# A change to a kernel

A Trainium2 kernel in raw Bass. Each change is traced through the code before it is run; then its result is given, and at the end why.

## The inputs

From the reference program:

~~~python
D_MODEL = 1024
BATCH = 1
SEQ = 256
DEPTH = 2
N_META = 16
D_ATTN = 512
D_REC = 512
D_MIX = D_ATTN + D_REC
ATTN_HEADS = 4
ATTN_HEAD_DIM = 64
V_HEAD_DIM = 2 * ATTN_HEAD_DIM
ROPE_DIM = ATTN_HEAD_DIM // 4
ROPE_THETA = 500000.0
REC_BLOCKS = 8
REC_BLOCK_DIM = D_REC // REC_BLOCKS
CONV_WIDTH = 4
LRU_C = 8.0
D_FF = -(-8 * D_MODEL // (3 * 256)) * 256
Q_BLOCK = 128
EPS = 1e-6
N_IN = 3 * D_ATTN + 2 * D_REC
GRID_W = 64
CTX_LEN = 256
NEG_INF = -1e30
MIX_WIDTH = D_MODEL
A_GROUPS = 4
A_CHUNK = 128
A_WIDTH = MIX_WIDTH // 2
A_GDIM = A_WIDTH // A_GROUPS
B_HEADS = 8
B_WIDTH = MIX_WIDTH - A_WIDTH
B_HDIM = B_WIDTH // B_HEADS
NA_ROWS = 8
NA_COLS = 16
NA_QCB = NA_COLS
NA_KCB = 2 * NA_COLS
C_HEADS = 16
C_KV_HEADS = 4
C_HDIM = D_MODEL // C_HEADS
C_QBLOCK = 128
ROPE_THETA_2 = 10000.0
D_FF_2 = 2816
CONV_W = 3
N_EVEN = (DEPTH + 1) // 2
N_ODD = DEPTH // 2
IN_AB = 2 * A_WIDTH + 3 * B_WIDTH
IN_C = (C_HEADS + 2 * C_KV_HEADS) * C_HDIM
_drawn_inputs = setup_inputs
def setup_inputs(seed=0):
    out = dict(first_inputs(seed))
    for name, value in second_inputs(seed + 1).items():
        if name != "x":
            out[name + "_2"] = value
    return out
def setup_inputs(seed=0):
    import zlib
    import numpy as np
    out = dict(_drawn_inputs(seed))
    spreads = {}
    factors = {'q_norm_g': 5.636,
     'k_norm_g': 4.985,
     'lambda_q2': 4.035,
     'subln_g': 3.866,
     'b_rg': 8.0,
     'b_ig': 8.0,
     'rec_norm_g': 3.589,
     'norm_ffn_g': 3.559,
     'a_b_s_2': 46.448,
     'a_v_g_2': 64.0,
     'b_rpb_2': 64.0,
     'c_q_g_2': 64.0,
     'c_k_g_2': 64.0,
     'conv_b_2': 52.867,
     'ctx_2': 3.201,
     'c_ctx_2': 3.305,
     'b_ada_2': 8.0,
     'norm_g_2': 6.278}
    for name, (base, spread) in spreads.items():
        noise = np.random.default_rng([zlib.crc32(name.encode()), seed]).standard_normal(out[name].shape)
        drawn = base * np.exp(spread * noise) if base else spread * noise
        out[name] = __import__('jax').numpy.asarray(drawn.astype(out[name].dtype))
    for name, factor in factors.items():
        out[name] = (out[name] * factor).astype(out[name].dtype)
    return out
~~~

## The kernel

This version passes the check below. Parts that the changes do not touch are left out, as marked.

~~~python
import math
from contextlib import ExitStack
import numpy as np
import concourse.bass as bass
from concourse import mybir
F32 = mybir.dt.float32
F32R = mybir.dt.float32r
ACT = mybir.ActivationFunctionType
ALU = mybir.AluOpType
AX_X = mybir.AxisListType.X
P = 128
D = 1024
KD = D // P
META = 16
SEQ = 256
CTX = 256
T1 = META + SEQ
T2 = SEQ + CTX
FF = 2816
FT = FF // P
FH = FT // 2
EPS = 1e-6
UNITS, UNIT = 4, KD * P
RAW = 4
CH = 2048
# ... lines 26 to 48 left out
    cols = (t % 64).astype(np.float32)[:, None] * inv
# ... lines 50 to 54 left out
    ident = np.eye(P, dtype=np.float32)
    ones = np.ones((P, P), np.float32)
    bones = np.kron(np.eye(2, dtype=np.float32), np.ones((64, 64), np.float32))
    spread = np.zeros((P, P), np.float32)
# ... lines 59 to 92 left out
LAM_COLS = 2 * 4 * 64
def program(nc, hT, ctxT, params, lamv, wgate, wsb, rpb, c_both, c_first, c_second,
            w_in1, w_out1, w_gu1, w_dn1, w_ada, w_in2, w_out2, w_qkv, w_outc, w_up2, w_dn2, out):
    ctx = ExitStack()
    with ctx:
        def sb(name, cols, dt=F32):
            return ctx.enter_context(nc.sbuf_tensor(name, [P, cols], dt))
        sems = {}
        def S(name):
            if name not in sems:
                sems[name] = ctx.enter_context(nc.semaphore(name))
            return sems[name]
        TH = T1 + CTX
# ... lines 106 to 108 left out
        raw = sb("raw", RAW * CH)
# ... lines 110 to 125 stand in the diff
        AH_t = sb("AH_t", FH * 512, F32R)
        AL_t = sb("AL_t", FH * 512, F32R)
        PA = ctx.enter_context(nc.psum_tensor("PA", [P, 4, 512], F32))
        PB = ctx.enter_context(nc.psum_tensor("PB", [P, 4, 512], F32))
        def tiles(t, start, n, width):
            return t[:, start:start + n * width].rearrange("p (n w) -> p n w", w=width)
        H = tiles(H_t, 0, KD, TH)
        XH, XL = tiles(XH_t, 0, KD, 512), tiles(XL_t, 0, KD, 512)
        XHf = tiles(XH_t.bitcast(F32), 0, KD, 512)
        RAWV = tiles(raw, 0, RAW, CH)
        WHf = WH_t.bitcast(F32)
        AH, AL = tiles(AH_t, 0, FH, 512), tiles(AL_t, 0, FH, 512)
# ... lines 138 to 144 stand in the diff
        eps = small[:, 0:1]
        nlam = small[:, 1:3]
        gsub = small[:, 3:5]
        nls = small[:, 5:13]
        pls = small[:, 13:21]
# ... lines 150 to 152 left out
        lsum = small[:, 33:37]
        cqg8 = small[:, 37:38]
# ... lines 155 to 157 left out
        A_MIX, G_MIX, A_FFN, G_FFN = range(4)
        total = {}
        def take(key, n):
            base = total.get(key, 0)
# ... lines 162 to 176 stand in the diff
                self.t0 = take("tile", n * self.tps)
                self.u0 = take("unit", n * self.tps * self.units)
                self.a0 = take("of_act", {"copy": n * self.outs, "glu": n}.get(kind, 0))
                self.d0 = take("of_dve", {"add": n * self.outs, "glu": n, "conv": n * self.outs}.get(kind, 0))
                self.h0 = take("hid", n if kind in ("glu", "conv") else 0)
                self.c0 = take("conv", n if kind == "conv" else 0)
                self.next = None
# ... lines 184 to 192 stand in the diff
                r, part = self.chunk(s, q)
                return 2 * (r // RAW) + (part + 1 if self.units == 1 else 2) + i * 2
            def place(self, s, q):
                return (self.u0 + (self.tps * s + q) * self.units) % UNITS * UNIT
# ... lines 197 to 214 left out
                        return rows
# ... lines 216 to 223 stand in the diff
        H2 = H[:, :, META:TH]
        prj1 = tiles(big, 0, 20, T1)
        prj2 = tiles(big, 0, 20, 512)
        lins = []
        def linear(*a, **k):
            L = Linear(*a, **k)
            if lins:
                lins[-1].next = L
# ... lines 232 to 237 stand in the diff
                self.index = take("n_sum", 1)
                self.q0 = take("n_sq", KD)
                self.a0 = take("n_acc", KD - 1)
                self.r0 = take("n_rt", 1)
                self.x0 = take("n_xn", KD)
                self.h0 = take("n_hi", KD * len(groups) if kind == "pre" else 0)
                self.xr0 = take("x_ready", KD * len(groups) if kind == "pre" else 0)
                self.p0 = take("post", KD if kind == "post" else 0)
                self.stat = None
# ... lines 247 to 262 stand in the diff
            return lambda k: ("x_ready", n.value("x_ready", k))
        def all_ready():
            v = total["x_ready"]
            return lambda k: ("x_ready", v)
# ... lines 267 to 272 left out
        writers = []
# ... lines 274 to 291 stand in the diff
            both = [(0, SEQ, (l, 0, A_MIX), (0, 0)), (SEQ, T2, (l, 1, A_MIX), (0, 1))]
# ... lines 293 to 295 left out
            if l == 0:
                plan.append(("linear", linear("copy", w_in2, 10, T2, XV, rdy, dst=prj2)))
                plan.append(("mix2", 0))
                mixed = lambda k: ("g_ready", k + 1) if k < 4 else ("a_low", 4 * (k - 3))
            else:
                plan.append(("linear", linear("copy", w_qkv, 4, SEQ, XV, rdy, dst=prj2)))
# ... lines 302 to 326 stand in the diff
        conv = [[tmp[:, F0 + (2 * j + x) * 512:F0 + (2 * j + x + 1) * 512] for x in range(2)] for j in range(2)]
# ... lines 328 to 331 left out
        def av(l, v, n0, n):
            return tiles(ada, l * 96, 48, 2)[:, n0:n0 + n, v]
        def shiftc(l, shift, k):
            return av(l, shift[1], shift[0] + k, 1)
        GR = 4 * T1
# ... lines 337 to 352 left out
        m1_AT = [tmp[:, 1536 + j * 384:1536 + (j + 1) * 384] for j in range(2)]
# ... lines 354 to 360 stand in the diff
        tail_mask = cphase[:, M0:M0 + T1]
# ... lines 362 to 390 left out
        m3_RHf = [AL_t.bitcast(F32)[:, 4352 + g * SEQ:4352 + (g + 1) * SEQ] for g in range(3)]
# ... lines 392 to 399 stand in the diff
                        body(i, s)
            else:
                groups = 0
            for s in range(groups * step, n):
                body(0, s)
        def first(i, s, n):
# ... lines 406 to 425 stand in the diff
                slot = r % RAW
# ... lines 427 to 465 stand in the diff
                    pe.wait_ge(S("of_dve"), L.d0)
                T, (hi, lo) = L.T, L.rhs
                def body(i, s):
                    for oo in range(L.outs):
# ... lines 470 to 481 left out
                        for n in range(L.kt):
# ... lines 483 to 487 left out
                            for m, (W, X) in enumerate(((WH_t, hi), (WH_t, lo), (WL_t, hi))):
                                mm = pe.matmul(PA[:, o % 4, 0:T], W[:, c:c + P], X[:, k, 0:T],
                                               start=(n == 0 and m == 0), stop=(n == L.kt - 1 and m == 2))
# ... lines 491 to 510 stand in the diff
                    pe.wait_ge(S("n_rt"), n.r0)
                pe.matmul(PB[:, 0, 0:n.T], ones, acc[:, 0:n.T], start=True, stop=True).then_inc(S("n_sum"), 1)
# ... lines 513 to 710 left out
            def mix3_pe(before):
# ... lines 712 to 755 left out
                def value(v, kb):
# ... lines 757 to 765 stand in the diff
                    linear_pe(x)
# ... lines 767 to 772 stand in the diff
# ... lines 773 to 776 left out
        def _(dve):
            count = [0]
            def link(ins):
                count[0] += 1
                ins.then_inc(S("dve_chain"), 1)
                dve.wait_ge(S("dve_chain"), count[0])
            def split_lo(L, i, s, q):
                r, part = L.chunk(s, q)
                w = L.place(s, q)
                dve.wait_ge(S("w_hi"), L.tile(i, s, q))
                dve.tensor_tensor(WL_t[:, w:w + L.cols], RAWV[:, r % RAW, part * UNIT:part * UNIT + L.cols],
                                  WHf[:, w:w + L.cols], ALU.subtract).then_inc(raw_done[r % RAW], L.units)
# ... lines 789 to 795 left out
            def linear_dve(L):
# ... lines 797 to 801 left out
                def body(i, s):
                    todo = L.freed(i, s)
                    def splits(q):
                        for x in todo[q]:
                            split_lo(*x)
                    if L.kind == "add":
                        for q in range(L.outs):
                            dve.wait_ge(S("out_ready"), L.tile(i, s, q))
# ... lines 810 to 829 left out
                        dve.wait_ge(S("out_ready"), L.tile(i, s, 1))
# ... lines 831 to 835 left out
                    elif L.kind == "conv":
# ... lines 837 to 846 left out
                        for x in range(2):
# ... lines 848 to 850 left out
                            dve.scalar_tensor_tensor(c[:, :, 0:SEQ - 1], ps[:, :, 1:SEQ], tap(o, 2), c[:, :, 0:SEQ - 1],
                                                     ALU.mult, ALU.add).then_inc(S("of_dve"), 1)
# ... lines 853 to 855 left out
# ... lines 856 to 868 stand in the diff
                T = n.T
# ... lines 870 to 877 stand in the diff
                        dve.wait_ge(S(done), n.value(done, k - 4))
                    for a, b, gain, _ in n.groups:
                        g = pcol(gain, k) if isinstance(gain[0], str) else modc(*gain, k)
                        ins = dve.scalar_tensor_tensor(xnb[k % 4][:, a:b], n.src[:, k, a:b], g, rt[:, a:b],
                                                       ALU.mult, ALU.mult)
                    ins.then_inc(S("n_xn"), 1)
                def low(k):
                    for g, (a, b, _, shift) in enumerate(n.groups):
# ... lines 886 to 888 left out
                        else:
                            ins = dve.scalar_tensor_tensor(XL[:, k, a:b], xnb[k % 4][:, a:b], shiftc(n.l, shift, k),
                                                           XHf[:, k, a:b], ALU.add, ALU.subtract)
                        ins.then_inc(S("x_ready"), 1)
                def update(k):
                    dve.wait_ge(S("n_xn"), n.value("n_xn", k))
                    dve.tensor_tensor(H2[:, k, 0:T], H2[:, k, 0:T], xnb[k % 4][:, 0:T], ALU.add).then_inc(S("post"), 1)
                lag = 1 if n.kind == "post" or len(n.groups) == 2 else 2
                for k in range(KD + lag):
                    if k < KD:
# ... lines 899 to 961 stand in the diff
                if stage == 0:
                    dve.wait_ge(S("wg_hi"), l + 1)
                    dve.tensor_tensor(wgl_t, wg_raw, wgh_f, ALU.subtract).then_inc(S("wg_lo"), 1)
# ... lines 965 to 1178 left out
            for what, x in plan:
                if what == "linear":
# ... lines 1181 to 1190 stand in the diff
                    mix3_dve()
        @block.scalar
        def _(act):
            count = [0]
            def link(ins):
                count[0] += 1
                ins.then_inc(S("act_chain"), 1)
                act.wait_ge(S("act_chain"), count[0])
            def split_hi(L, i, s, q):
                r, part = L.chunk(s, q)
                w = L.place(s, q)
                act.wait_ge(raw_loaded[r % RAW], 16 * (r // RAW + 1) + i * 16)
                act.activation(WH_t[:, w:w + L.cols], RAWV[:, r % RAW, part * UNIT:part * UNIT + L.cols],
# ... lines 1204 to 1210 stand in the diff
                        act.wait_ge(S("n_sum"), n.index)
                    dst = acc
# ... lines 1213 to 1217 left out
            def linear_act(L):
# ... lines 1219 to 1221 left out
                def body(i, s):
                    todo = L.freed(i, s)
                    def done(q):
                        act.wait_ge(S("out_ready"), L.tile(i, s, q))
                    def splits(q):
                        for x in todo[q]:
                            split_hi(*x)
# ... lines 1229 to 1255 left out
                    elif L.kind == "conv":
                        if not first(i, s, 2) or L.tile0:
                            act.wait_ge(S("hid"), L.h0 + s - 1 + i * st)
                        for x in range(2):
# ... lines 1260 to 1262 left out
                            act.activation(conv[s % 2][x][:, 0:T], PA[:, o % 4, 0:T], ACT.Identity,
                                           bias=biasv(L.layer)[:, bass.ds(c, 1)],
                                           scale=tapv(L.layer, 1)[:, bass.ds(c, 1)]).then_inc(S("conv_mid"), 1)
# ... lines 1266 to 1268 left out
                        act.activation(g, g, ACT.Silu).then_inc(S("conv_silu"), 1)
# ... lines 1270 to 1293 stand in the diff
                T = n.T
# ... lines 1295 to 1303 stand in the diff
                            act.wait_ge(S("post"), n.value("post", k))
                            square(n.stat, k, H2[:, k, 0:n.stat.T])
                    return
                for k in range(KD):
                    act.wait_ge(S("n_xn"), n.value("n_xn", k))
                    for a, b, _, shift in n.groups:
                        x = xnb[k % 4][:, a:b]
                        if shift is None:
                            ins = act.activation(XH[:, k, a:b], x, ACT.Copy)
# ... lines 1313 to 1331 stand in the diff
                    act.activation(wgh_t, wg_raw, ACT.Copy).then_inc(S("wg_hi"), 1)
                elif stage == 1:
                    act.wait_ge(S("of_act"), L.a0 + 4)
                    for i in range(4):
                        ins = act.activation(XC[:, i, :], XR[:, i, :], ACT.Identity, bias=pcol(("cb", l), i),
                                             scale=pcol(("cw", l), 12 + i))
                    ins.then_inc(S("lr_c"), 1)
                elif stage == 3:
                    act.wait_ge(S("lr_xc"), l + 1)
                    act.activation(XCH, XC, ACT.Copy).then_inc(S("lr_xh"), 1)
                    act.wait_ge(S("of_act"), L.a0 + 8)
                    act.activation(GA, GA, ACT.Gelu_apprx_tanh)
                elif stage in (4, 5):
                    act.wait_ge(S("lr_g"), 2 * l + stage - 3)
                    for i in (2 * stage - 8, 2 * stage - 7):
                        act.activation(RG[:, i, :], PB[:, i % 2 * 2, 0:T1], ACT.Sigmoid, bias=pcol(("brg", l), i))
                        last = act.activation(IG[:, i, :], PB[:, i % 2 * 2 + 1, 0:T1], ACT.Sigmoid,
# ... lines 1349 to 1509 left out
            for idx, (what, x) in enumerate(plan):
                if what == "linear":
                    linear_act(x)
# ... lines 1513 to 1518 stand in the diff
                    mix2_act(before)
# ... lines 1520 to 1543 left out
def kernel(**inputs):
# ... lines 1545 to 1569 left out
    put("cqg", np.tile(i["c_q_g_2"][0], 2)[:, None])
# ... lines 1571 to 1583 left out
    arrays = {
# ... lines 1585 to 1593 left out
        "w_in1": np.stack([tiles_of(w_in[l], 0, KD, 2) for l in range(2)]),
# ... lines 1595 to 1601 stand in the diff
        "w_outc": tiles_of(wo, 0, KD, 2),
        "w_up2": np.stack([tiles_of(pairs(i["w_up_2"][l]), 0, KD, 2) for l in range(2)]),
# ... lines 1604 to 1615 left out
~~~

## The check

Each version is built for the chip and then run in the instruction-level simulator with its race detector on. The run must end, and the outputs must be finite and agree with the reference within bounds. A version can fail by a data race, a semaphore race, a deadlock, NaN or inf, wrong values, a read of memory that it has not written, or a refusal by the build. The simulator fills memory that was never written with NaN and refuses most reads of bytes that still belong to an earlier tile.

## Change 1, to the kernel above

~~~diff
--- before.py
+++ after.py
@@ -110,16 +110,15 @@
         WH_t = sb("WH_t", 2 * CH, F32R)
         WL_t = sb("WL_t", 2 * CH, F32R)
         Y = sb("Y", 4096)
-        tmp = sb("tmp", 5184)
-        cboth = sb("cboth", 512)
+        tmp = sb("tmp", 5120)
+        cboth = sb("cboth", 384)
         cphase = sb("cphase", 2048)
         par = sb("par", NPARAM)
         small = sb("small", 64)
         ada = sb("ada", 2 * 96)
         mod = sb("mod", 2 * 2 * 40)
-        sc = sb("sc", 64)
-        cvec_t = sb("cvec_t", 16)
-        cpart_t = sb("cpart_t", 4 * KD, F32R)
+        sc = sb("sc", 40)
+        cpad_t = sb("cpad_t", KD * 32)
         spread = sb("spread", P, F32R)
         with nc.sbuf_tensor("big", [P, 2 * FH * 512], F32) as big:
             pass
@@ -138,7 +137,6 @@
         AHf = tiles(AH_t.bitcast(F32), 0, FH, 512)
         YV = tiles(Y, 0, KD, 512)
         ident, ones, bones = cboth[:, 0:128], cboth[:, 128:256], cboth[:, 256:384]
-        adav = tiles(ada, 0, 48, 4)
         def pcol(name, i=0, n=1):
             c = PARAM[name][0] + i
             return par[:, c:c + n]
@@ -162,15 +160,15 @@
             total[key] = base + n
             return base
         class Linear:
-            def __init__(self, kind, src, n, T, rhs, ready, dst=None, tile0=0, kt=KD, ada_src=None,
-                         ada0=0, layer=0):
+            def __init__(self, kind, src, n, T, rhs, ready, dst=None, tile0=0, kt=KD, ada=None, layer=0):
                 self.kind, self.src, self.n, self.T, self.rhs, self.ready = kind, src, n, T, rhs, ready
-                self.dst, self.tile0, self.kt, self.ada_src, self.ada0, self.layer = dst, tile0, kt, ada_src, ada0, layer
+                self.dst, self.tile0, self.kt, self.ada, self.layer = dst, tile0, kt, ada, layer
                 self.outs = 2 if kt == KD else 1
                 self.cols = kt * P
-                self.mul = 2 if ada_src is not None else 1
+                self.mul = 1 if ada is None else 2
                 self.step = RAW // self.mul
-                self.tps = self.outs + 2 * (self.mul - 1)
+                self.loop = ada is None or n > KD
+                self.tps = self.outs
                 self.units = 1 if kt == KD else 2
                 self.lag = UNITS // (self.tps * self.units)
                 self.raw0 = take("raw", n * self.mul)
@@ -184,9 +182,8 @@
                 self.stat = None
                 self.lru = None
                 self.order = list(range(kt))
-                self.flush = None
             def chunk(self, s, q):
-                return self.raw0 + self.mul * s + q // 2, q % 2
+                return self.raw0 + self.mul * s, q
             def tile(self, i, s, q):
                 return self.t0 + self.tps * s + q + 1 + i * (self.step * self.tps)
             def split(self, i, s, q):
@@ -216,8 +213,7 @@
             def head(self):
                 return [(s, q) for s in range(self.lag) for q in range(self.tps)]
             def group(self, s):
-                a = self.ada0 + s
-                return self.layer * 12 + a // 2, a % 2
+                return (self.ada + s) // 2, (self.ada + s) % 2
         XV = (XH, XL)
         ACTV = (AH, AL)
         H1 = H[:, :, 0:T1]
@@ -232,6 +228,10 @@
             lins.append(L)
             return L
         plan = []
+        ada_at = [0]
+        def ada_chunks(n):
+            ada_at[0] += n
+            return ada_at[0] - n
         class Norm:
             def __init__(self, kind, l, T, src, groups, alone=False):
                 self.kind, self.l, self.T, self.src, self.groups, self.alone = kind, l, T, src, groups, alone
@@ -247,16 +247,14 @@
             def value(self, name, k):
                 return {"n_sq": self.q0 + k + 1, "n_acc": self.a0 + k, "n_xn": self.x0 + k + 1,
                         "post": self.p0 + k + 1, "x_ready": self.xr0 + (k + 1) * len(self.groups)}[name]
-        def ffn(l, T, kind, w_up, w_dn, dst, ready, ada_src=None, layer=0):
+        def ffn(l, T, kind, w_up, w_dn, dst, ready, ada_up=False, ada_down=False):
             for hf in range(2):
-                up = linear(kind, w_up[l], FH, T, XV, ready, ada_src=ada_src, ada0=2 + FH * hf, layer=layer,
+                up = linear(kind, w_up[l], FH, T, XV, ready, ada=ada_chunks(FH) if ada_up else None, layer=l,
                             tile0=FH * hf)
                 plan.append(("linear", up))
                 down_kind = "add" if (kind == "glu" or hf == 1) else "copy"
                 dn = linear(down_kind, w_dn[l], KD, T, ACTV, lambda k, h0=up.h0: ("hid", h0 + k + 1), dst=dst, kt=FH,
-                            tile0=KD * hf)
-                if ada_src is not None and hf == 1:
-                    dn.flush = layer * 12 + 11
+                            tile0=KD * hf, ada=ada_chunks(KD) if ada_down else None)
                 plan.append(("linear", dn))
             return dn
         def tiles_ready(n):
@@ -274,18 +272,21 @@
         for l in range(2):
             n = norm(writers, "pre", l, T1, H1, [(0, T1, ("mixg", l), None)])
             rdy = tiles_ready(n)
-            a = linear("copy", w_in1[l], 4, T1, XV, rdy, dst=prj1)
-            b = linear("copy", w_in1[l], 6, T1, XV, rdy, dst=prj1, tile0=8)
-            a.lru, b.lru = (l, 0), (l, 4)
-            plan += [("linear", a), ("linear", b), ("mix1", l)]
+            for tile0, n in ((0, 2), (4, 2), (8, 6)):
+                a = linear("copy", w_in1[l], n, T1, XV, rdy, dst=prj1, tile0=tile0,
+                           ada=ada_chunks(2) if l and tile0 == 0 else None)
+                a.lru = (l, tile0 // 2)
+                plan.append(("linear", a))
+            plan.append(("mix1", l))
             x0 = take("x_ready", 5)
             writers = [linear("add", w_out1[l], 2, T1, XV, lambda k, x0=x0: ("x_ready", x0 + (k + 2 if k < 4 else 1)),
-                              dst=H1, ada_src=w_ada[l], ada0=0, layer=l),
-                       linear("add", w_out1[l], 2, T1, XV, all_ready(), dst=H1, tile0=4)]
+                              dst=H1, ada=ada_chunks(2)),
+                       linear("add", w_out1[l], 2, T1, XV, all_ready(), dst=H1, tile0=4, ada=ada_chunks(2))]
             writers[0].order = [4, 5, 6, 7, 0, 1, 2, 3]
             plan += [("linear", x) for x in writers]
             n = norm(writers, "pre", l, T1, H1, [(0, T1, ("ffng", l), None)])
-            writers = [ffn(l, T1, "glu", w_gu1, w_dn1, H1, tiles_ready(n), ada_src=w_ada[l], layer=l)]
+            writers = [ffn(l, T1, "glu", w_gu1, w_dn1, H1, tiles_ready(n), ada_up=True)]
+        plan.append(("turn", ada_at[0] // 2 - 1))
         plan.append(("mods", 0))
         writers = []
         for l in range(2):
@@ -302,25 +303,30 @@
                 plan.append(("linear", linear("copy", w_qkv, 2, T2, XV, rdy, dst=prj2, tile0=8)))
                 plan.append(("mix3", 0))
                 mixed = lambda k: ("a_low", 16 + 2 * (k + 1))
-            w = linear("copy", w_out2 if l == 0 else w_outc, 4, T, XV, mixed, dst=YV)
+            w = linear("copy", w_out2 if l == 0 else w_outc, 4, T, XV, mixed, dst=YV,
+                       ada=ada_chunks(4) if l == 0 else None)
             plan.append(("linear", w))
             groups = [(0, SEQ, (l, 0, G_MIX), None), (SEQ, T2, (l, 1, G_MIX), None)][:T // SEQ]
             n = norm([w], "post", l, T, YV, groups)
             groups = [(0, SEQ, (l, 0, A_FFN), (24, 0)), (SEQ, T2, (l, 1, A_FFN), (24, 1))][:T // SEQ]
             n = norm([n], "pre", l, T, H2, groups)
-            w = ffn(l, T, "conv", w_up2, w_dn2, YV, tiles_ready(n), layer=l)
+            w = ffn(l, T, "conv", w_up2, w_dn2, YV, tiles_ready(n), ada_up=l == 0, ada_down=l == 0)
+            if l == 0:
+                plan.append(("turn", ada_at[0] // 2 - 1))
             groups = [(0, SEQ, (l, 0, G_FFN), None), (SEQ, T2, (l, 1, G_FFN), None)][:T // SEQ]
             writers = [norm([w], "post", l, T, YV, groups)]
-        cvec = cvec_t.rearrange("p (k v) -> p k v", v=2)
-        cpart = cpart_t.rearrange("p (k v) -> p k v", v=4)
-        cpartf = cpart_t.bitcast(F32).rearrange("p (k v) -> p k v", v=4)
-        adag = tiles(ada, 0, 24, 8)
-        ada_rows = Y[0:4, 0:512]
-        fold = small[0:4, 38:40]
+            if l == 0:
+                plan.append(("mods", 1))
+        assert ada_at[0] == 96
+        turned = {x + 1 for what, x in plan if what == "turn"} | {0}
+        cpad = cpad_t.rearrange("p (k v) -> p k v", v=32)
+        adag = tiles(ada, 0, 48, 4)
+        ada_rows = cphase[:, 1792:2048]
+        fold = small[:, 38:40]
         sqb = [tmp[:, 0:512], tmp[:, 512:1024]]
         rt = tmp[:, 1024:1536]
         xnb = [tmp[:, 1536 + j * 544:1536 + (j + 1) * 544] for j in range(4)]
-        acc = tmp[:, 4672:5184]
+        acc = tmp[:, 4160:4672]
         F0 = 1536 + 4 * T1
         glu_g = [tmp[:, F0 + j * T1:F0 + (j + 1) * T1] for j in range(2)]
         glu_p = [tmp[:, F0 + (2 + j) * T1:F0 + (3 + j) * T1] for j in range(2)]
@@ -354,7 +360,7 @@
         m1_P = [tiles(tmp, 2304 + j * 2 * T1, 2, T1) for j in range(2)]
         m1_A = [tmp[:, 2304 + 4 * T1 + j * T1:2304 + 4 * T1 + (j + 1) * T1] for j in range(2)]
         m1_row = [tmp[:, 2304 + 6 * T1 + j * T1:2304 + 6 * T1 + (j + 1) * T1] for j in range(2)]
-        lr_row = tmp[:, 2304 + 8 * T1:2304 + 9 * T1]
+        lr_row = Y[:, 3 * GR:3 * GR + T1]
         c1c = cphase[:, 0:T1].unsqueeze(1)
         c1s = cphase[:, T1:2 * T1].unsqueeze(1)
         M0 = 2 * T1
@@ -392,8 +398,8 @@
         m3_sums = [PB[:, 0, 0:SEQ], PB[:, 0, SEQ:T2], PB[:, 1, 0:SEQ]]
         raw_loaded = [S(f"raw_loaded{i}") for i in range(RAW)]
         raw_done = [S(f"raw_done{i}") for i in range(RAW)]
-        def repeat(eng, n, step, body):
-            groups = n // step
+        def repeat(eng, n, step, body, loop=True):
+            groups = n // step if loop else 0
             if groups >= 2:
                 with eng.Fori(0, groups) as i:
                     for s in range(step):
@@ -406,20 +412,23 @@
             return isinstance(i, int) and s < n
         def before_norm(eng, idx):
             if idx == 0:
-                eng.wait_ge(S("hT_loaded"), 16)
                 return
             eng.wait_ge(S("mods"), 1)
             eng.wait_ge(S("ctx_loaded"), 16)
+        head = lins[0].head()
+        ada_done = [x + 1 for what, x in plan if what == "turn"]
         qkv2 = lins[[what for what, x in plan if what in ("linear", "mix3")].index("mix3") - 1]
         qkv_done = [x.a0 + x.n * x.outs for x in lins if x.lru and x.lru[1] == 4]
         block = ctx.enter_context(nc.Block())
         @block.sync
         def _(sp):
+            for k in range(0, KD, 2):
+                sp.dma_start(H1[:, k:k + 2, :], hT[k * P:(k + 2) * P].rearrange("(k p) t -> p k t", p=P)).then_inc(
+                    S(f"hT_loaded{k // 2}"), 16)
+            sp.dma_start(cboth[:, :], c_both[:, 0:384]).then_inc(S("cboth_loaded"), 16)
             sp.dma_start(par[:, :], params).then_inc(S("par_loaded"), 16)
-            sp.dma_start(tmp[:, 4096:4096 + LAM_COLS], lamv).then_inc(S("par_loaded"), 16)
-            sp.dma_start(cboth[:, :], c_both).then_inc(S("cboth_loaded"), 16)
-            sp.dma_start(H1, hT.rearrange("(k p) t -> p k t", p=P)).then_inc(S("hT_loaded"), 16)
-            sp.dma_start(H2[:, :, SEQ:T2], ctxT.rearrange("(k p) t -> p k t", p=P)).then_inc(S("ctx_loaded"), 16)
+            sp.dma_start(tmp[:, 4480:4608], c_both[:, 384:512]).then_inc(S("lam_loaded"), 16)
+            sp.dma_start(tmp[:, 4608:4608 + LAM_COLS], lamv).then_inc(S("lam_loaded"), 16)
             nf = c_first.shape[1]
             def load(i, s, L, which):
                 r = L.raw0 + L.mul * s + which
@@ -427,39 +436,41 @@
                 if not first(i, r, RAW):
                     sp.wait_ge(raw_done[slot], 2 * (r // RAW) + i * 2)
                 if which:
-                    src = L.ada_src[L.ada0 + s + i * L.step]
+                    src = w_ada[L.ada + s + i * L.step]
                 elif L.kt == KD:
                     src = L.src[(L.tile0 if L.kind in ("glu", "conv") else L.tile0 // 2) + s + i * L.step]
                 else:
                     src = L.src[L.tile0 + s + i * L.step]
-                sp.dma_start(RAWV[:, slot, 0:(CH if which else L.outs * L.cols)], src).then_inc(raw_loaded[slot], 16)
+                sp.dma_start(RAWV[:, slot, 0:(1024 if which else L.outs * L.cols)], src).then_inc(raw_loaded[slot], 16)
             for idx, (what, L) in enumerate(plan):
                 if what == "linear":
                     if L.lru and L.lru[1] == 4:
                         if L.lru[0]:
-                            sp.wait_ge(S("n_sum"), plan[idx - 2][1].index + 1)
+                            sp.wait_ge(S("n_sum"), plan[idx - 3][1].index + 1)
                         sp.dma_start(wg_raw, wgate[L.lru[0]]).then_inc(S("wg_loaded"), 16)
                     def body(i, s, L=L):
                         for which in range(L.mul):
                             load(i, s, L, which)
-                    repeat(sp, L.n, L.step, body)
+                    repeat(sp, L.n, L.step, body, L.loop)
                     if L is lins[0]:
                         sp.dma_start(cphase[:, 0:nf], c_first).then_inc(S("cfirst_loaded"), 16)
-            sp.wait_ge(S("post"), total["post"])
-            sp.dma_start(out.rearrange("(k p) t -> p k t", p=P), H2[:, :, 0:SEQ]).then_inc(S("stored"), 16)
-            sp.wait_ge(S("stored"), 16)
+                        sp.dma_start(H2[:, :, SEQ:T2], ctxT.rearrange("(k p) t -> p k t", p=P)).then_inc(
+                            S("ctx_loaded"), 16)
+            for k in range(0, KD, 2):
+                sp.wait_ge(S("post"), total["post"] - KD + k + 2)
+                sp.dma_start(out[k * P:(k + 2) * P].rearrange("(k p) t -> p k t", p=P),
+                             H2[:, k:k + 2, 0:SEQ]).then_inc(S("stored"), 16)
+            sp.wait_ge(S("stored"), 16 * KD // 2)
         @block.tensor
         def _(pe):
             def turn_ada(G, i):
                 pe.wait_ge(S("ada_row"), G + 1 + i)
                 if G:
                     pe.wait_ge(S("ada_free"), G + i)
-                for t in range(4):
+                for t in range(2):
                     mm = pe.matmul(PB[:, 2, 2 * t:2 * t + 2], ada_rows[:, t * P:(t + 1) * P], fold, start=True, stop=True)
                 mm.then_inc(S("ada_col"), 1)
             def linear_pe(L):
-                if L.flush is not None:
-                    turn_ada(L.flush, 0)
                 if L.a0:
                     pe.wait_ge(S("of_act"), L.a0)
                 if L.d0:
@@ -491,20 +502,19 @@
                         mm.then_inc(S("out_ready"), 1)
                     if L.lru:
                         lru_pe(L.lru[0], L.lru[1] + s)
-                    if L.ada_src is not None:
+                    if L.ada is not None:
                         G, half = L.group(s)
-                        if half == 0 and L.ada0 + s:
+                        r = L.raw0 + 2 * s + 1
+                        if half == 0 and not (isinstance(i, int) and G in turned):
                             turn_ada(G - 1, i)
-                        for q in (2, 3):
-                            w = L.place(s, q)
-                            pe.wait_ge(raw_done[L.chunk(s, q)[0] % RAW], L.split(i, s, q))
-                            for n in range(2):
-                                k = 4 * half + 2 * (q - 2) + n
-                                for m, W in enumerate((WH_t, WL_t)):
-                                    mm = pe.matmul(PB[0:4, 1, :], cpart[:, k, :], W[:, w + n * 512:w + (n + 1) * 512],
-                                                   start=(k == 0 and m == 0), stop=(k == KD - 1 and m == 1))
-                            mm.then_inc(S("out_ready"), 1)
-                repeat(pe, L.n, L.step, body)
+                        pe.wait_ge(raw_loaded[r % RAW], 16 * (r // RAW + 1) + i * 16)
+                        if half == 0 and G:
+                            pe.wait_ge(S("ada_row"), G + i)
+                        for j in range(4):
+                            mm = pe.matmul(PB[32 * j:32 * j + 32, 1, 0:256], cpad[:, 4 * half + j, :],
+                                           RAWV[:, r % RAW, j * 256:(j + 1) * 256], start=(half == 0), stop=(half == 1))
+                        mm.then_inc(raw_done[r % RAW], 2)
+                repeat(pe, L.n, L.step, body, L.loop)
             def norm_pe(n):
                 pe.wait_ge(S("n_acc"), n.value("n_acc", KD - 1))
                 if n.r0:
@@ -757,9 +767,7 @@
                     g = (v // 2) // 4 * 2 + v % 2
                     return m3_V[:, kb, g * 64:(g + 1) * 64]
                 attend_pe(32, 32, scores, lambda u: range(4), value, lambda v: (0, v % 2 * 64, 0), lambda t: None)
-            pe.wait_ge(S("cvec_ready"), 2)
             pe.wait_ge(S("cboth_loaded"), 16)
-            pe.wait_ge(S("spread_ready"), 1)
             before = None
             for what, x in plan:
                 if what == "linear":
@@ -767,6 +775,11 @@
                     before = x
                 elif what == "norm":
                     norm_pe(x)
+                    if x.index == 0:
+                        pe.wait_ge(S("cvec_ready"), 2)
+                        pe.wait_ge(S("spread_ready"), 1)
+                elif what == "turn":
+                    turn_ada(x, 0)
                 elif what == "mix1":
                     mix1_pe(x)
                 elif what == "mix2":
@@ -856,13 +869,10 @@
                         dve.tensor_tensor(a, a, g, ALU.mult).then_inc(S("conv_prod"), 1)
                         splits(1)
                         hidden_low(i, s, a)
-                    if L.kind != "glu":
-                        for q in range(L.outs, L.tps):
-                            splits(q)
                     if L.lru:
                         lru_dve(L.lru[0], L.lru[1] + s)
                 m = max(L.n - L.lag, 0)
-                repeat(dve, m, L.step, body)
+                repeat(dve, m, L.step, body, L.loop)
                 for s in range(m, L.n):
                     body(0, s)
             def norm_dve(n):
@@ -870,8 +880,13 @@
                 if n.alone:
                     for k in range(1, KD):
                         accumulate(n, k)
+                if n.index == 0:
+                    split_lo(lins[0], 0, *head[0])
                 dve.wait_ge(S("n_rt"), n.r0 + 1)
                 link(dve.reciprocal(rt[:, 0:T], rt[:, 0:T]))
+                if n.index == 0:
+                    split_lo(lins[0], 0, *head[1])
+                    dve.wait_ge(S("par_loaded"), 16)
                 def scale(k):
                     if k >= 4:
                         done = "x_ready" if n.kind == "pre" else "post"
@@ -899,63 +914,64 @@
                         scale(k)
                     if k >= lag and n.kind == "pre":
                         low(k - lag)
+                    if n.index == 0 and k in (5, 6):
+                        split_lo(lins[0], 0, *head[k - 3])
                     if k >= 1 and n.kind == "post":
                         update(k - 1)
                         if n.stat and k >= 2:
                             accumulate(n.stat, k - 2)
                 if n.stat:
                     accumulate(n.stat, KD - 1)
+            def columns_dve():
+                dve.wait_ge(S("par_loaded"), 16)
+                dve.wait_ge(S("lam_loaded"), 32)
+                for j in range(4):
+                    a = 4608 + j * 128
+                    last = dve.tensor_tensor_reduce(tmp[:, 4416:4480], tmp[:, a:a + 64], tmp[:, a + 64:a + 128], 1.0, 0.0,
+                                                    ALU.mult, ALU.add, lsum[:, j:j + 1])
+                    link(last)
+                dve.tensor_scalar(cqg8, pcol("cqg"), 0.125, None, ALU.mult).then_inc(S("lam_dot"), 1)
+                for l in range(2):
+                    li = 0.8 - 0.6 * math.exp(-0.3 * l)
+                    dve.tensor_scalar(gsub[:, l:l + 1], pcol(("subg", l)), 1.0 - li, None, ALU.mult)
+                dve.wait_ge(S("lam_exp"), 1)
+                for l in range(2):
+                    li = 0.8 - 0.6 * math.exp(-0.3 * l)
+                    dve.scalar_tensor_tensor(nlam[:, l:l + 1], lsum[:, 2 * l + 1:2 * l + 2], -li,
+                                             lsum[:, 2 * l:2 * l + 1], ALU.add, ALU.subtract)
+                dve.wait_ge(S("lru_exp"), 1)
+                e, z, z2, p = (sc[:, 8 * j:8 * j + 8] for j in range(4))
+                link(dve.tensor_scalar(z, e, 2.0, None, ALU.add))
+                link(dve.reciprocal(z, z))
+                link(dve.tensor_tensor(z, z, e, ALU.mult))
+                link(dve.tensor_tensor(z2, z, z, ALU.mult))
+                link(dve.tensor_scalar(p, z2, 1.0 / 17, None, ALU.mult))
+                for c in (15, 13, 11, 9, 7, 5, 3):
+                    link(dve.scalar_tensor_tensor(p, p, 1.0 / c, z2, ALU.add, ALU.mult))
+                link(dve.scalar_tensor_tensor(p, p, 1.0, z, ALU.add, ALU.mult))
+                link(dve.tensor_scalar(z2, pcol("lru", 0, 8), 0.0, 8.0, ALU.min, ALU.mult))
+                link(dve.scalar_tensor_tensor(nls, p, -16.0, z2, ALU.mult, ALU.add))
+                dve.tensor_scalar(pls, nls, -1.0, None, ALU.mult).then_inc(S("nls_ready"), 1)
             dve.memset(small[:, 0:1], EPS).then_inc(S("eps_ready"), 1)
-            dve.wait_ge(S("cvec_hi"), 1)
-            dve.tensor_tensor(cpart[:, :, 2:4], cvec, cpartf[:, :, 0:2], ALU.subtract).then_inc(S("cvec_ready"), 1)
+            dve.memset(cpad_t[:, :], 0.0).then_inc(S("cpad_zero"), 1)
             dve.wait_ge(S("cboth_loaded"), 16)
-            dve.tensor_tensor(fold, ident[0:4, 0:2], ident[0:4, 2:4], ALU.add).then_inc(S("cvec_ready"), 1)
-            dve.wait_ge(S("par_loaded"), 32)
-            for j in range(4):
-                a = 4096 + j * 128
-                last = dve.tensor_tensor_reduce(sc[:, 0:64], tmp[:, a:a + 64], tmp[:, a + 64:a + 128], 1.0, 0.0,
-                                                ALU.mult, ALU.add, lsum[:, j:j + 1])
-                link(last)
-            dve.tensor_scalar(cqg8, pcol("cqg"), 0.125, None, ALU.mult).then_inc(S("lam_dot"), 1)
-            for l in range(2):
-                li = 0.8 - 0.6 * math.exp(-0.3 * l)
-                dve.tensor_scalar(gsub[:, l:l + 1], pcol(("subg", l)), 1.0 - li, None, ALU.mult)
-            dve.wait_ge(S("lam_exp"), 1)
-            for l in range(2):
-                li = 0.8 - 0.6 * math.exp(-0.3 * l)
-                dve.scalar_tensor_tensor(nlam[:, l:l + 1], lsum[:, 2 * l + 1:2 * l + 2], -li,
-                                         lsum[:, 2 * l:2 * l + 1], ALU.add, ALU.subtract)
-            dve.wait_ge(S("lru_exp"), 1)
-            e, z, z2, p = (sc[:, 8 * j:8 * j + 8] for j in range(4))
-            link(dve.tensor_scalar(z, e, 2.0, None, ALU.add))
-            link(dve.reciprocal(z, z))
-            link(dve.tensor_tensor(z, z, e, ALU.mult))
-            link(dve.tensor_tensor(z2, z, z, ALU.mult))
-            link(dve.tensor_scalar(p, z2, 1.0 / 17, None, ALU.mult))
-            for c in (15, 13, 11, 9, 7, 5, 3):
-                link(dve.scalar_tensor_tensor(p, p, 1.0 / c, z2, ALU.add, ALU.mult))
-            link(dve.scalar_tensor_tensor(p, p, 1.0, z, ALU.add, ALU.mult))
-            link(dve.tensor_scalar(z2, pcol("lru", 0, 8), 0.0, 8.0, ALU.min, ALU.mult))
-            link(dve.scalar_tensor_tensor(nls, p, -16.0, z2, ALU.mult, ALU.add))
-            dve.tensor_scalar(pls, nls, -1.0, None, ALU.mult).then_inc(S("nls_ready"), 1)
-            for s, q in lins[0].head():
-                split_lo(lins[0], 0, s, q)
-            def mods_dve():
-                dve.wait_ge(S("ada_free"), 24)
-                for l in range(2):
-                    for v in range(2):
-                        link(dve.tensor_tensor(av(l, v, 0, 48), av(l, v, 0, 48), pcol(("bada", l), 0, 48), ALU.add))
-                for l in range(2):
-                    for v in range(2):
-                        def m(what):
-                            c = ((l * 2 + v) * 5 + what) * 8
-                            return mod[:, c:c + 8]
-                        def g(j):
-                            return pcol(("ng", l), 8 * j, 8)
-                        dve.scalar_tensor_tensor(m(A_MIX), av(l, v, 8, 8), 1.0, g(0), ALU.add, ALU.mult)
-                        dve.tensor_tensor(m(G_MIX), av(l, v, 16, 8), g(1), ALU.mult)
-                        dve.scalar_tensor_tensor(m(A_FFN), av(l, v, 32, 8), 1.0, g(2), ALU.add, ALU.mult)
-                        last = dve.tensor_tensor(m(G_FFN), av(l, v, 40, 8), g(3), ALU.mult)
+            link(dve.tensor_tensor(fold, ident[:, 0:2], ident[:, 32:34], ALU.add))
+            link(dve.tensor_tensor(fold, fold, ident[:, 64:66], ALU.add))
+            dve.tensor_tensor(fold, fold, ident[:, 96:98], ALU.add).then_inc(S("cvec_ready"), 1)
+            def mods_dve(l):
+                dve.wait_ge(S("ada_free"), ada_done[l])
+                for v in range(2):
+                    link(dve.tensor_tensor(av(l, v, 0, 48), av(l, v, 0, 48), pcol(("bada", l), 0, 48), ALU.add))
+                for v in range(2):
+                    def m(what):
+                        c = ((l * 2 + v) * 5 + what) * 8
+                        return mod[:, c:c + 8]
+                    def g(j):
+                        return pcol(("ng", l), 8 * j, 8)
+                    dve.scalar_tensor_tensor(m(A_MIX), av(l, v, 8, 8), 1.0, g(0), ALU.add, ALU.mult)
+                    dve.tensor_tensor(m(G_MIX), av(l, v, 16, 8), g(1), ALU.mult)
+                    dve.scalar_tensor_tensor(m(A_FFN), av(l, v, 32, 8), 1.0, g(2), ALU.add, ALU.mult)
+                    last = dve.tensor_tensor(m(G_FFN), av(l, v, 40, 8), g(3), ALU.mult)
                 link(last)
                 dve.tensor_copy(sc[:, 32:33], sc[:, 0:1]).then_inc(S("mods"), 1)
             def lru_dve(l, stage):
@@ -1181,10 +1197,12 @@
                     linear_dve(x)
                 elif what == "norm":
                     norm_dve(x)
+                    if x.index == 0:
+                        columns_dve()
                 elif what == "mix1":
                     mix1_dve(x)
                 elif what == "mods":
-                    mods_dve()
+                    mods_dve(x)
                 elif what == "mix2":
                     mix2_dve()
                 elif what == "mix3":
@@ -1204,7 +1222,7 @@
                                ACT.Copy).then_inc(S("w_hi"), 1)
             def ada_columns(G, i):
                 act.wait_ge(S("ada_col"), G + 1 + i)
-                act.activation(adag[:, G + i, :], PB[:, 2, 0:8], ACT.Copy).then_inc(S("ada_free"), 1)
+                act.activation(adag[:, G + i, :], PB[:, 2, 0:4], ACT.Copy).then_inc(S("ada_free"), 1)
             def square(n, k, src):
                 if k == 0:
                     if n.index:
@@ -1270,24 +1288,23 @@
                         splits(1)
                         act.wait_ge(S("conv_prod"), L.c0 + s + 1 + i * st)
                         hidden_high(i, s, conv[s % 2][0][:, 0:T])
-                    if L.ada_src is not None:
+                    if L.ada is not None:
                         G, half = L.group(s)
-                        if half == 0 and L.ada0 + s:
+                        if half == 0 and not (isinstance(i, int) and G in turned):
                             ada_columns(G - 1, i)
-                        for q in (L.outs, L.outs + 1):
-                            done(q)
-                            splits(q)
                         if half == 1:
-                            act.activation(ada_rows, PB[0:4, 1, :], ACT.Copy).then_inc(S("ada_row"), 1)
+                            r = L.raw0 + 2 * s + 1
+                            act.wait_ge(raw_done[r % RAW], 2 * (r // RAW) + 2 + i * 2)
+                            if G:
+                                act.wait_ge(S("ada_col"), G + i)
+                            act.activation(ada_rows, PB[:, 1, 0:256], ACT.Copy).then_inc(S("ada_row"), 1)
                     if L.lru:
                         lru_act(L.lru[0], L.lru[1] + s, L)
                     if L.kind == "glu":
                         act.wait_ge(S("of_dve"), L.d0 + s + 1 + i * st)
                         hidden_high(i, s, glu_p[s % 2])
-                if L.flush is not None:
-                    ada_columns(L.flush, 0)
                 m = max(L.n - L.lag, 0)
-                repeat(act, m, L.step, body)
+                repeat(act, m, L.step, body, L.loop)
                 for s in range(m, L.n):
                     body(0, s)
             def norm_act(n, idx):
@@ -1295,9 +1312,15 @@
                 if n.alone:
                     before_norm(act, idx)
                     for k in range(KD):
+                        if idx == 0:
+                            act.wait_ge(S(f"hT_loaded{k // 2}"), 16)
                         square(n, k, n.src[:, k, 0:T])
+                if idx == 0:
+                    split_hi(lins[0], 0, *head[0])
                 act.wait_ge(S("n_sum"), n.index + 1)
                 act.activation(rt[:, 0:T], PB[:, 0, 0:T], ACT.Sqrt, bias=eps, scale=1.0 / D).then_inc(S("n_rt"), 1)
+                if idx == 0:
+                    split_hi(lins[0], 0, *head[1])
                 if n.kind == "post":
                     if n.stat:
                         for k in range(KD):
@@ -1313,19 +1336,20 @@
                         else:
                             ins = act.activation(XH[:, k, a:b], x, ACT.Identity, bias=shiftc(n.l, shift, k))
                         ins.then_inc(S("n_hi"), 1)
-            act.wait_ge(S("par_loaded"), 32)
-            act.activation(cvec_t[:, :], pcol("cvec", 0, 16), ACT.Silu).then_inc(S("cvec_silu"), 1)
-            act.wait_ge(S("cvec_silu"), 1)
-            act.activation(cpart[:, :, 0:2], cvec, ACT.Copy).then_inc(S("cvec_hi"), 1)
-            act.wait_ge(S("lam_dot"), 1)
-            act.activation(lsum, lsum, ACT.Exp).then_inc(S("lam_exp"), 1)
-            link(act.activation(sc[:, 0:8], pcol("lru", 0, 8), ACT.Abs))
-            act.activation(sc[:, 0:8], sc[:, 0:8], ACT.Exp, scale=-1.0).then_inc(S("lru_exp"), 1)
-            act.wait_ge(S("cboth_loaded"), 16)
-            act.activation(spread[:, :], cboth[:, 384:512], ACT.Copy).then_inc(S("spread_ready"), 1)
+                    if idx == 0 and k in (3, 4):
+                        split_hi(lins[0], 0, *head[k - 1])
             act.wait_ge(S("eps_ready"), 1)
-            for s, q in lins[0].head():
-                split_hi(lins[0], 0, s, q)
+            def columns_act():
+                act.wait_ge(S("par_loaded"), 16)
+                act.wait_ge(S("cpad_zero"), 1)
+                act.activation(cpad[:, :, 0:2], pcol("cvec", 0, 16).rearrange("p (k v) -> p k v", v=2),
+                               ACT.Silu).then_inc(S("cvec_ready"), 1)
+                act.wait_ge(S("lam_loaded"), 32)
+                act.activation(spread[:, :], tmp[:, 4480:4608], ACT.Copy).then_inc(S("spread_ready"), 1)
+                act.wait_ge(S("lam_dot"), 1)
+                act.activation(lsum, lsum, ACT.Exp).then_inc(S("lam_exp"), 1)
+                link(act.activation(sc[:, 0:8], pcol("lru", 0, 8), ACT.Abs))
+                act.activation(sc[:, 0:8], sc[:, 0:8], ACT.Exp, scale=-1.0).then_inc(S("lru_exp"), 1)
             def lru_act(l, stage, L):
                 if stage == 0:
                     act.wait_ge(S("wg_loaded"), 16 * (l + 1))
@@ -1513,6 +1537,10 @@
                     before = x
                 elif what == "norm":
                     norm_act(x, idx)
+                    if idx == 0:
+                        columns_act()
+                elif what == "turn":
+                    ada_columns(x, 0)
                 elif what == "mix1":
                     mix1_act(x, before)
                 elif what == "mix2":
@@ -1595,7 +1623,7 @@
         "w_out1": np.stack([tiles_of(i["w_out"][l], 0, KD, 2) for l in range(2)]),
         "w_gu1": np.stack([tiles_of(pairs(i["w_gu"][l]), 0, KD, 2) for l in range(2)]),
         "w_dn1": np.stack([down(i["w_down"][l]) for l in range(2)]),
-        "w_ada": i["w_ada_2"].reshape(2, 2, 4, P, 12, 512).transpose(0, 4, 1, 3, 2, 5).reshape(2, 24, P, CH),
+        "w_ada": i["w_ada_2"].reshape(2, 2, 4, P, 24, 256).transpose(0, 4, 1, 3, 2, 5).reshape(96, P, 1024),
         "w_in2": tiles_of(i["w_in_ab_2"][0], 0, KD, 2),
         "w_out2": tiles_of(i["w_out_ab_2"][0], 0, KD, 2),
         "w_qkv": tiles_of(wq, 0, KD, 2),
~~~

### Trace

1. The diff in order.
- Buffers: tmp 5184 to 5120, cboth 512 to 384, sc 64 to 40. cvec_t and cpart_t leave; cpad_t (256 columns, F32) arrives.
- Linear: `ada` replaces `ada_src`; tps is now `outs`; `loop` is new; `chunk` gives `raw0 + mul*s, q`; `group` counts pairs over both layers; `flush` goes.
- Plan: `ada_chunks`, "turn" entries, mods per layer. The input projection, formerly n=4 plus n=6, becomes three linears: n=2, 2, 6.
- Regions: ada_rows moves to cphase[1792:2048], fold becomes 128 partitions, acc moves to 4160, lr_row moves into Y.
- SP: hT in four DMAs, new lam_loaded, 1024-column ada loads, output stored in four parts.
- PE: ada matmuls read RAWV directly into four quadrants of PB bank 1 and increment raw_done by 2; two turns instead of four.
- DVE and ACT: head splits interleaved with the first norm, start-up work moved into columns_dve and columns_act, ada handling rewritten.
- Host: w_ada becomes [96, P, 1024].

2. Ada totals. First half, l=0: 2+2+11+11 = 26. For l=1: 2+2+2+11+11 = 28, total 54. The first turn is 54//2-1 = 26. Second half, l=0: 4+11+8+11+8 = 42, total 96, so the assert holds. `turned` is {0, 27, 48}. Group 27 starts at chunk 54 in an unlooped n=4 linear, so `isinstance(i, int)` skips its turn as intended. ada_done is [27, 48], and mods 0 needs groups 0 to 23 only.

3. Layout. A w_ada row is (l, g, half) with free order (j, 256), and matmul j uses `cpad[:, 4 * half + j, :]`, which is k = 4*half+j. Group G writes `adag[:, G, :]`, ada columns 4G to 4G+3, equal to l*96 + (2g+t)*2 + v. This agrees with `av`.

4. Do the four quadrant outputs disturb each other? Each has 32 columns of cpad and lands on partitions 32j to 32j+31. The Trainium skill's PSUM page says `first_mm` clears bank × written quadrants only, so start at half 0 and accumulation at half 1 are independent per quadrant. cpad is zeroed over all 256 columns before ACT writes columns 0:2, so unused rows become zero and fold, the sum of four identity slices, adds rows v, 32+v, 64+v, 96+v. Operands are F32 on both sides.

5. Raw slots. A KD weight chunk gives raw_done two increments of 1, a down chunk one of 2, an ada chunk 2 from PE. SP waits `2 * (r // RAW) + i * 2`. With mul=2, step=2, one loop trip covers four raws, once per slot. For a looped up with n=11: groups 5 on SP and PE, m=9 gives 4 groups on ACT and DVE, then s=8, then tail 9 and 10. Place advances 2*2 = 4 units per trip, which is UNITS.

6. Ada handshake. PE at half 0 of G waits ada_row G, made by ACT at half 1 of G-1; ACT then waits ada_col G. Before overwriting ada_rows for G, ACT waits ada_col G. The middle trip adds i to both sides. No cycle arises here.

7. Start-up. lam data is tmp 4608:5120, inside the new 5120; spread source is 4480:4608. The product scratch 4416:4480 overlaps acc[:, 0:272], which is 4160:4432. DVE passed `n_rt` 1 before that, so PE had finished reading acc. ACT reaches `lam_dot` only after its norm part, and DVE increments it without needing later ACT work. Head splits: DVE at k=5 needs w_hi 3, issued by ACT after k=3, whose n_xn 4 is already given. This part drains.

8. Variable `n` is rebound by `for tile0, n in (...)`. `rdy = tiles_ready(n)` was formed earlier through an argument, and n is assigned again before the next norm use. Harmless.

9. The split projection and its LRU stages. `a.lru = (l, tile0 // 2)` gives starting stages 0, 2, 4. Source tiles are 0 to 3, 4 to 7, 8 to 19, matching the old coverage. `qkv_done` and the wgate test still find exactly one linear with lru[1] == 4, and `plan[idx - 3]` is the norm.

10. What do the stages take from L? ACT calls `lru_act(L.lru[0], L.lru[1] + s, L)`. Stage 1 is s=1 of the first linear and waits `L.a0 + 4`. For l=0, a0=0 and the first linear gives n*outs = 4 counts, so 4 is reached.

11. Stage 3 is printed and unchanged: `act.wait_ge(S("of_act"), L.a0 + 8)`. Before the change L was the n=4 linear, a0=0, and after s=3 of_act stood at 8, so it passed. Now stage 3 is s=1 of the second linear. Its `a0` comes from `take("of_act", ...)` after the first took 4, so a0=4 and the wait asks for 12. Outputs finished by then: 4 from the first linear plus 4 here, 8.

12. Can another engine supply counts 9 to 12? The accounting gives of_act for copy linears (n*outs) and glu; of_dve has no copy entry. The next four copy outputs belong to the third linear. The increment lines are left out, but the name, PE's `pe.wait_ge(S("of_act"), L.a0)` and stage 1 waiting on them in ACT's own stream make ACT the copier. ACT's body for the third linear follows this wait in program order. ACT therefore waits for its own later increments.

13. Who else stops? PE may start the third linear, since its a0 of 8 is met, but its PA tiles are never copied; DVE and PE then lack ACT's products. No timing removes the block, and it comes at l=0, before any ada chunk is used.

14. Remaining places. lr_row is Y 3264:3536, inside 4096. The c_second load into cphase is left out, so whether it reaches column 1792 cannot be settled. That lies far after the stop.

15. Weighing: the ada path, layout and start-up hold on the printed lines. The stage 3 wait of 12 against a reachable 8 is certain on every schedule and is met in the first layer's projection. The forecast is a deadlock on the ACT queue.

Verdict before the run: it deadlocks (chance of passing: 4 in 100).

### Result

The version deadlocked.

~~~text
DeadlockException: Deadlock detected!
simulate(): machine quiescent with 53 timeline(s) still parked — deadlock:
  core 0 I-12559: parked on SemWait { wait: SyncWait { sync_type: semaphore, id: 126, ant_name: Some("of_act"), wait_mode: sem_ge_imm, wait_value: Some(12), wait_reg: None }, receive_overhead_ns: 8 }
  core 0 I-1355: parked on SemWait { wait: SyncWait { sync_type: semaphore, id: 130, ant_name: Some("lr_sg"), wait_mode: sem_ge_imm, wait_value: Some(1), wait_reg: None }, receive_overhead_ns: 29 }
[cut]
~~~

## Trying a fix

Steps 11 and 12 found it: `of_act`, wait value 12 in the message, is stage 3's `L.a0 + 8` with `a0` now 4, against 8 reachable counts. The repair must ask for the second linear's own four copies. The `lr_sg` line is likely a follower; the message is cut.

~~~diff
--- before.py
+++ after.py
@@ -1364,5 +1364,5 @@
                     act.wait_ge(S("lr_xc"), l + 1)
                     act.activation(XCH, XC, ACT.Copy).then_inc(S("lr_xh"), 1)
-                    act.wait_ge(S("of_act"), L.a0 + 8)
+                    act.wait_ge(S("of_act"), L.a0 + 4)
                     act.activation(GA, GA, ACT.Gelu_apprx_tanh)
                 elif stage in (4, 5):
~~~

Stage 3 now waits for 8 in the first layer, which ACT's copies give before the wait, and the same relative count holds in the second. Stage 1 already uses its own linear's `a0`, and the third linear keeps its stages. The wait still covers all copies into GA. The risk is a second fault that the stop hid: the left-out stages, the smaller tmp, or a constant load that reaches `ada_rows`. Chance of passing: 80 in 100.

The patched version passed the check.

The run confirms that waiting for 8 copies in the first layer removes the deadlock, and it showed none of the further faults that the forecast allowed for; the patched version was not run on a chip. The patch cures the fault: `L.a0 + 4` on the second linear covers every copy that the former wait covered. It gives up no overlap and no part of the change. Stage 1, with the same base and constant, needs no mending.

## Why change 1 failed

A wait of the form base plus constant holds only while the base belongs to the linear from which the constant was counted. The rule comes from the code's counting through `take`. Before the change, stages 1 and 3 ran on one n=4 linear, which protected the line. A chip would hang too: the Trainium skill's page on debugging hangs names an unsatisfiable semaphore wait as a cause, and no printed line lets another engine raise the count; the lines that raise it are left out.

The trace in hindsight. The forecast was right. Step 11 decided it, and step 12 excluded another supplier. Step 12 inferred the copying engine because the lines that increment `of_act` are left out; the run agrees with that inference. Step 14 left the extent of the `c_second` load open for the same reason; the patched version's pass shows that the check found no conflict there, and settles nothing about the chip. The ada handshake and start-up code of steps 4 to 7 stand unaltered in the patched version. The trace named no second fault, and the run showed none.

To carry over. When a linear is split into several, recompute every wait of the form base plus constant in the stages hung on it, since each piece after the first takes a new base while the constant still counts from the old one.
